# A change to a kernel

A Trainium2 kernel in raw Bass. Each change is traced through the code before it is run; then its result is given, and at the end why.

## The inputs

From the reference program:

~~~python
D_MODEL = 1024
BATCH = 1
SEQ = 512
DEPTH = 1
DEC_BATCH = 8
DEC_SEQ = 8
PAST_LEN = 2048
PAGE_SIZE = 128
NORM_EPS = 1e-6
SSM_D_INNER = 2 * D_MODEL
SSM_HEAD_DIM = 64
SSM_N_HEADS = SSM_D_INNER // SSM_HEAD_DIM
SSM_N_GROUPS = 8
SSM_D_STATE = 128
SSM_CONV_WIDTH = 4
SSM_CONV_DIM = SSM_D_INNER + 2 * SSM_N_GROUPS * SSM_D_STATE
SSM_BC_WIDTH = SSM_N_GROUPS * SSM_D_STATE
SSM_CHUNK = 128
ATTN_HEAD_DIM = 64
ATTN_N_HEADS = D_MODEL // ATTN_HEAD_DIM
ATTN_N_KV_HEADS = 4
ATTN_Q_PER_KV = ATTN_N_HEADS // ATTN_N_KV_HEADS
ATTN_Q_WIDTH = ATTN_N_HEADS * ATTN_HEAD_DIM
ATTN_KV_WIDTH = ATTN_N_KV_HEADS * ATTN_HEAD_DIM
WINDOW = 128
ROPE_THETA = 10000.0
PEER_N_KEYS = 128
PEER_N_EXPERTS = PEER_N_KEYS * PEER_N_KEYS
PEER_HEADS = 8
PEER_QUERY_DIM = 128
PEER_HALF_DIM = PEER_QUERY_DIM // 2
PEER_TOPK = 16
PEER_BLOCK = 128
IN_SPLIT_SIZES = (SSM_D_INNER, SSM_CONV_DIM, SSM_N_HEADS, ATTN_Q_WIDTH, ATTN_KV_WIDTH, ATTN_KV_WIDTH, D_MODEL, D_MODEL)
~~~

The reference program's inputs, by name, type and shape:

~~~text
x_prompt: float32 [1, 512, 1024]
x_sample: float32 [8, 8, 1024]
state_conv: float32 [1, 8, 3, 4096]
state_ssm: float32 [1, 8, 32, 64, 128]
cache_k_window: float32 [1, 8, 128, 4, 64]
cache_v_window: float32 [1, 8, 128, 4, 64]
norm_mix_w: float32 [1, 1024]
w_in: float32 [1, 1024, 9760]
conv_w: float32 [1, 4, 4096]
conv_b: float32 [1, 4096]
dt_bias: float32 [1, 32]
a_log: float32 [1, 32]
d_skip: float32 [1, 32]
ssm_norm_w: float32 [1, 2048]
w_ssm_out: float32 [1, 2048, 1024]
attn_sinks: float32 [1, 16]
w_attn_out: float32 [1, 1024, 1024]
w_out: float32 [1, 1024, 1024]
norm_ffn_w: float32 [1, 1024]
peer_w_q: float32 [1, 1024, 1024]
peer_sub_keys: float32 [1, 2, 128, 64]
peer_u: float32 [1, 16384, 1024]
peer_v: float32 [1, 16384, 1024]
norm_final_w: float32 [1024]
~~~

## The kernel

This version passes the check below. Parts that the changes do not touch are left out, as marked.

~~~python
from contextlib import ExitStack
import concourse.bass as bass
from concourse import mybir
import numpy as np
F32 = mybir.dt.float32
F32R = mybir.dt.float32r
BF16 = mybir.dt.bfloat16
U32 = mybir.dt.uint32
ALU = mybir.AluOpType
ACT = mybir.ActivationFunctionType
AX = mybir.AxisListType
P = 128
D = 1024
# ... lines 14 to 20 left out
NC = CHUNKS + 1
# ... lines 22 to 36 left out
SU = NC * NG
HALF_D = INNER // 2
WIN = 128
EXPERTS = 16384
ET = EXPERTS // P
# ... lines 42 to 48 stand in the diff
N_XBC = 1
N_GS = N_XBC + CX
N_Z = N_GS + GS_E
N_QKV = N_Z + CI
N_GT = N_QKV + 12
N_ATT = N_GT + GT_N
N_SSM = N_ATT + KD
N_SSL = N_SSM + 2 * GS_B
# ... lines 57 to 63 stand in the diff
TURNS = DT // (4 * QUADS)
BLOCKS = DT // TB
BTURNS = TURNS // BLOCKS
# ... lines 67 to 73 left out
N_LU = N_GU + BLOCKS * BLOCK_U
N_V = N_PQ + PH + ET
N_ALL = N_V + ET
U_ROUTE = 2 * PH - 2 + AHEAD_U
# ... lines 78 to 94 stand in the diff
P_SSL = P_SSM + GS_B
P_OUT = P_SSL + 2 * (KD - GS_B)
P_PQ = P_OUT + KD
P_SHIFT = N_PQ - P_PQ
# ... lines 99 to 101 left out
C_N = C_SEL + NB
# ... lines 103 to 105 left out
class Idx:
    def __init__(self, base, i=0, stride=0):
        self.b, self.i, self.s = base, i, stride
        self.par = base % 2
        if isinstance(i, int):
            base, i, stride = base + i * stride, 0, 0
        self.v = base + i * stride if stride else base
        self.half = base // 2 + i * (stride // 2) if stride else base // 2
        self.first = not stride and base < 2
        self.quart = ((self.v if isinstance(self.v, int) else self.b) - N_V) // 4 + i * (stride // 4)
def plus(n, k):
    return Idx(n.b + k, n.i, n.s)
# ... lines 118 to 124 stand in the diff
    def mark(self, ins):
        ins.then_inc(self.sem, 1)
        self.n += 1
# ... lines 128 to 131 left out
    def link(self, ins):
        self.mark(ins)
        self.wait()
    def enter(self, i, first, per):
        self.total, self.per = self.base + self.n, per
        self.base, self.n = i * per + (self.total - first * per), 0
    def leave(self, turns):
        assert self.n == self.per, (self.n, self.per)
        self.base, self.n = self.total + turns * self.per, 0
# ... lines 141 to 154 left out
def dram(t, i):
    if isinstance(i, int):
        return t[i]
    return t[bass.ds(i, 1)].rearrange("a p c -> (a p) c")
def dram3(t, i):
    if isinstance(i, int):
        return t[:, i]
    return t[:, bass.ds(i, 1)].rearrange("p a i t -> (p a) i t")
def build(nc, xT, wt, pu, pv, consts, params, fin_row, subk, conv_in, ropes, amask, smask, s_in, kct, kc, vc,
          yT, y_rows, conv_p, conv_s, ssm_p, ssm_s, kw_p, vw_p, kw_s, vw_s):
    g_dram = nc.dram_tensor("gates_dense", [P, BLOCKS, P, TB], F32).ap()
    acum_dram = nc.dram_tensor("decay_sums", [NC, NH, P], F32).ap()
    act_dram = nc.dram_tensor("activations", [ET, P, DT], F32).ap()
# ... lines 168 to 174 stand in the diff
        edge = [base]
        def region(nbytes):
            at_ = edge[0]
            edge[0] += (nbytes + 31) // 32 * 32
            assert edge[0] <= nc.sbuf_usable_end, edge[0]
            return [at_, at_ + nbytes]
        def put(reg, name, shape, dt=F32):
            size = 4 * int(np.prod(shape[1:]))
            t = nc.alloc_sbuf_tensor_at(name, shape, dt, offset=reg[0])
            reg[0] += (size + 31) // 32 * 32
            assert reg[0] <= reg[1], name
            return t
# ... lines 187 to 190 left out
            return r + [r[0]]
        raw_r, split_r = fixed(2 * 4096), fixed(4 * 4096)
        h_r = fixed(2 * 18432)
        x_r = fixed(18432)
# ... lines 195 to 200 stand in the diff
        HL = put(h_r, "h_lo", [P, KD, T], F32R)
        X = put(x_r, "x", [P, KD, T])
        C = put(misc, "consts_sb", [P, C_N])
# ... lines 204 to 214 left out
        IDX = put(misc, "row_idx", [P, ROWS_N], U32)
        SG = put(misc, "row_gate", [P, ROWS_N])
        DOT = put(misc, "row_dot", [P, ROWS_N])
# ... lines 218 to 313 left out
        TIH = put(p_r, "top_idx_head", [P, NC, 2, TOPK], U32)
# ... lines 315 to 323 left out
        PCK = put(p_r, "pick", [P, PH, TOPK], U32)
# ... lines 325 to 328 left out
        EIJ = put(p_r, "expert_parts", [P, 3, PH * TOPK])
        SUM = put(p_r, "gate_sum", [P, 2, PH])
        g_r = over(r3)
        ACCS = put(over(r3), "row_acc", [P, D])
        HSB = nc.alloc_sbuf_tensor_at("h_rows_b", [P, D], F32, offset=r3[2] + 4 * D)
        ACCB = nc.alloc_sbuf_tensor_at("row_acc_b", [P, D], F32, offset=r3[2] + 4 * D)
        OJ = [put(g_r, f"onehot_j{i}", [P, 4, P]) for i in range(QUADS)]
        AI = [put(g_r, f"onehot_i{i}", [P, 4, P]) for i in range(QUADS)]
        HS = put(g_r, "h_rows", [P, D])
        GR = [put(g_r, f"row{i}", [P, D]) for i in range(4)]
        GR += [nc.alloc_sbuf_tensor_at(f"row{i}", [P, D], F32, offset=sk_at + 4096 * (i - 4))
               for i in range(4, RING)]
        gb_r = [over(r1)[0], r2[1]]
# ... lines 342 to 351 stand in the diff
        wlo += [put(k_r, f"wlo{i}", [P, KD, P], F32R) for i in (4, 5)]
        hu_r = over(r2)
        UH = put(hu_r, "weighted_hi", [P, KD, T], F32R)
        UL = put(hu_r, "weighted_lo", [P, KD, T], F32R)
        ACH = [put(e_r, f"act_hi{i}", [P, DT], F32R) for i in range(4)]
        ACL = [put(e_r, f"act_lo{i}", [P, DT], F32R) for i in range(4)]
        GE = [put(e_r, f"gelu{i}", [P, DT]) for i in range(4)]
        G4 = [put(e_r, f"g_tiles{i}", [P, BLOCKS, 4 * TB]) for i in range(2)]
# ... lines 360 to 376 left out
        def sem(name):
            return ctx.enter_context(nc.semaphore(name))
# ... lines 379 to 383 left out
        bcast_in = [sem(f"bcast_in{i}") for i in range(4)]
        acum_copied, rows_out, e2_in, e2_ready = [
# ... lines 386 to 392 stand in the diff
            sem(n) for n in ("row_used", "dots_done", "dot_gelu", "rows_done", "rows_turned")]
        sums_ready, added, sqf_ready, tok_std = [sem(n) for n in ("sums_ready", "added", "sqf_ready", "tok_std")]
        squares_summed, inv_spread, scaled, y_half = [
            sem(n) for n in ("squares_summed", "inv_spread", "scaled", "y_half")]
        act_out = [sem(f"act_out{i}") for i in range(2)]
        g_out = [sem(f"g_out{i}") for i in range(2)]
        raw_in = [sem(f"raw_in{i}") for i in range(2)]
        stored, ssm_stored = sem("stored"), sem("ssm_stored")
        hi_done, split_ready, tile_done = sem("hi_done"), sem("split_ready"), sem("tile_done")
# ... lines 402 to 412 left out
        cb_ready, act_own, e_ready, ec_ready, ce_ready, mt_ready = [
            sem(n) for n in ("cb_ready", "act_own", "e_ready", "ec_ready", "ce_ready", "mt_ready")]
# ... lines 415 to 434 left out
            sem(n) for n in ("score_ready", "score_copied", "head_done")]
        gmax, gexp, parts_ready, parts_turned, routed = [
# ... lines 437 to 443 stand in the diff
        def _(sp):
            def load(n, src):
                if not n.first:
                    sp.wait_ge(split_ready, n.v - 1)
                sp.dma_start(raw[n.par][:, :], src).then_inc(raw_in[n.par], 16)
# ... lines 449 to 451 left out
            for k in range(2):
                load(Idx(k), dram(wt, k))
            ahead = (N_GS + 3) // 2
# ... lines 455 to 537 left out
            for b in range(SB):
                rows = slice(b * SL, (b + 1) * SL)
                sp.dma_start(kw_s[b, WIN - SL:WIN, :], ktok[rows, 2 * P:4 * P]).then_inc(stored, 16)
                sp.dma_start(vw_s[b, WIN - SL:WIN, :], VK[rows, NC, :]).then_inc(stored, 16)
            load(Idx(N_GT + 4), dram(wt, N_GT + 4))
            with sp.Fori((N_GT + 5) // 2, N_V // 2) as i:
                for k in range(2):
# ... lines 545 to 565 stand in the diff
                if k == 2:
                    sp.wait_ge(y_half, 1)
                else:
# ... lines 569 to 571 left out
        def _(pool):
            def low(n):
                slot = slot_of(n)
# ... lines 575 to 577 left out
                pool.tensor_tensor(lo, raw[n.par][:, :], hi.bitcast(F32), ALU.subtract).then_inc(split_ready, 1)
            def rows(g):
# ... lines 580 to 583 left out
                else:
                    q = g - ROWS
                    (table, s), b = ((pu, ROWS + q) if q < B_DOTS else (pv, slot_at(q))), q % RING_V
                    pool.wait_ge(row_used, ROWS if q < RING_V else g + 1 - RING_V)
# ... lines 588 to 634 left out
            for g in range(NG):
                low(Idx(N_QKV + 4 + g))
                pool.wait_ge(zsq_ready, 2 * g + 2)
                pool.tensor_tensor(SQG[:, g, :], SQG[:, g, :], TMP[g % 2][:, :], ALU.add).then_inc(zsq_added, 1)
# ... lines 639 to 665 left out
            pool.dma_start(parts_dram[:, :, :, :].rearrange("t c l s -> t c (l s)"),
                           EIJ[DT - (CHUNKS - 1) * P:DN - (CHUNKS - 1) * P, :, :]).then_inc(b_moved, 16)
            for t in range(TURNS):
                for x in range(TURN_ROWS[t]):
                    rows(RING + sum(TURN_ROWS[:t]) + x)
                if t == 0:
                    pool.wait_ge(b_moved, 16)
                    for l in range(LANES):
                        pool.dma_start(EIB[l * NB:(l + 1) * NB, :, :], parts_dram[:, :, l, :]).then_inc(b_moved, 16)
# ... lines 675 to 683 left out
        def _(pe):
            def project(n, p, xh, xl, k0=0, first=True, last=True, l0=0, parts=None, landed=0, bank=None, turn=None, free=None):
                slot = slot_of(n)
                bank = 2 * p.par if bank is None else bank
                pe.wait_ge(split_ready, n.v + 1)
                if first and not p.first:
                    pe.wait_ge(slot_used[p.par], p.half if free is None else free)
                for k in range(KD):
                    if parts is not None:
                        pe.wait_ge(parts, landed + k + 1)
# ... lines 694 to 701 left out
                mm.then_inc(tile_done, 1)
            def project_pair(n, p):
                for j in range(2):
                    pe.wait_ge(split_ready, plus(n, j).v + 1)
                for k in range(KD):
                    pe.wait_ge(h_ready, KD + k + 1)
                    for j in range(2):
                        slot, par = slot_of(plus(n, j)), plus(p, j).par
# ... lines 710 to 714 left out
                        if k == KD - 1:
                            mm.then_inc(tile_done, 1)
# ... lines 717 to 844 left out
            def project_z(m, past=None, past_at=None, new=None, new_at=(), new_from=0, cb=None):
                n = Idx(N_Z + m)
                slot = slot_of(n)
# ... lines 848 to 886 left out
            def gate_raw(n, h, ps, sem):
                slot = slot_of(n)
# ... lines 889 to 922 left out
            slot = slot_of(n)
# ... lines 924 to 1055 left out
            slot = slot_of(n)
# ... lines 1057 to 1103 left out
            def single(n):
                p, slot = plus(n, -P_SHIFT), slot_of(n)
# ... lines 1106 to 1114 left out
            def single_pair(n):
# ... lines 1116 to 1119 left out
                for k in range(KD):
                    pe.wait_ge(h_ready, 3 * KD + k + 1)
                    for j in range(2):
                        slot, p = slot_of(plus(n, j)), plus(n, j - P_SHIFT)
# ... lines 1124 to 1126 left out
                        if k == KD - 1:
                            mm.then_inc(tile_done, 1)
# ... lines 1129 to 1170 left out
            def gates(t, quads, first=False):
                for k in quads:
                    pe.wait_ge(hot_ready, t * QUADS + (k + 1))
                    pe.wait_ge(hot_act, t * QUADS + (k + 1))
                    if not first:
                        pe.wait_ge(g_copied, t * QUADS + (k + 1 - QUADS))
# ... lines 1177 to 1201 left out
            pe.wait_ge(g_copied, TURNS * QUADS)
# ... lines 1203 to 1212 left out
            def down(n, v, first=False):
                s = slot_of(n)
                b = (n.b - N_V) % 4
                pe.wait_ge(split_ready, n.v + 1)
                pe.wait_ge(act_ready, v + 1)
# ... lines 1218 to 1225 left out
                mm.then_inc(tile_done, 1)
# ... lines 1227 to 1240 left out
            pe.wait_ge(split_ready, N_ALL)
            pe.wait_ge(act_ready, ET)
            pe.wait_ge(row_used, ROWS + B_ADDS + B_DOTS)
# ... lines 1244 to 1260 left out
        def _(act):
# ... lines 1262 to 1267 left out
            def weighted_high(w0, k):
                act.activation(UH[:, k, :], X[:, k, :], ACT.Copy, scale=Q[:, w0 + k:w0 + k + 1]).then_inc(hh_ready, 1)
# ... lines 1270 to 1275 left out
            def norm_high(turn):
                for k in range(KD):
                    act.wait_ge(hn_ready, turn * KD + k + 1)
                    act.activation(HH[:, k, :], TMP[k % 2][:, :], ACT.Copy).then_inc(hh_ready, 1)
# ... lines 1280 to 1282 left out
            def high(n, lag=2):
                slot = slot_of(n)
                if slot > 3:
                    lag = n.v + 1 - N_PQ if n.v > 3 else 0
                if lag:
                    act.wait_ge(tile_done, n.v - lag + 1)
# ... lines 1289 to 1295 stand in the diff
            touch()
            for k in range(KD):
                if k % 2 == 0:
# ... lines 1299 to 1324 left out
            def fill(n, m, k, first=False):
                if not first:
                    if not (isinstance(n.v, int) and n.v == N_XBC + 2):
                        high(plus(n, 2))
                    else:
                        act.wait_ge(tile_done, n.v + 1)
# ... lines 1331 to 1333 left out
                else:
                    act.wait_ge(tile_done, N_XBC + 2)
# ... lines 1336 to 1374 left out
            act.activation(ACT_[:, SEQ:T], PS[5][0:NH, 0:NS], ACT.Copy).then_inc(acum_copied, 1)
# ... lines 1376 to 1384 left out
            def take_early(t, h):
                act.wait_ge((ga_half, tile_done)[h], (t, N_GS + t)[h] + 1)
                act.activation(early_half(t, h), PS[2 - 2 * t + h][:, 0:HT], ACT.Copy).then_inc(ga_used, 1)
# ... lines 1388 to 1400 left out
            def exps(u):
# ... lines 1402 to 1411 left out
                ins.then_inc(act_own, 1)
                act.wait_ge(act_own, u + 1)
# ... lines 1414 to 1416 left out
            def take_b(j):
# ... lines 1418 to 1422 left out
                act.activation(BTK[0:L, 2 * q:2 * q + 2, :],
                               PS[0 if c == CHUNKS and q > 1 else 3][0:L, 0:2 * P].rearrange("p (g n) -> p g n", g=2),
                               ACT.Copy).then_inc(b_taken, 1)
            def z_tile(m):
                if m >= 2:
                    act.wait_ge(yz_ready, m - 1)
                for h in range(2):
                    act.wait_ge((z_half, tile_done)[h], (m, N_Z + m)[h] + 1)
                    act.activation(TMP[m % 2][:, h * HT:(h + 1) * HT], PS[2 + h][:, 0:HT], ACT.Silu)\
                        .then_inc(zs_ready, 1)
                    if m % 2 == 0 and h == (m == 0):
                        act.wait_ge(off_ready, m + 2)
                        act.activation(PAST[:, :], past_bank(m // 2)[:, :], ACT.Copy).then_inc(past_copied, 1)
# ... lines 1436 to 1570 left out
            def gate(n, p, buf, tiles, sem=None, value=None):
                high(plus(n, 2))
                if sem is not None:
                    act.wait_ge(sem, value)
                halves(TMP[buf], p, ACT.Sigmoid).then_inc(slot_used[p.par], 1)
                for k in range(1, tiles):
                    high(plus(n, 2 + k))
            def rinv_back(g, k):
                act.dma_start(RB[k][:, :], zinv_dram[g:g + 1, :].to_broadcast([P, T]) if isinstance(g, int) else
                              zinv_dram[bass.ds(g, 1), :].to_broadcast([P, T])).then_inc(bcast_in[k], 16)
# ... lines 1581 to 1587 left out
            def gate_back(m, k):
                act.dma_start(TMP[k][:, :], dram(ga_dram, m)).then_inc(ga_back[k], 16)
# ... lines 1590 to 1632 left out
            act.wait_ge(tile_done, N_OUT)
# ... lines 1634 to 1648 left out
            def queries(n, h, k):
                high(plus(n, 2))
                act.wait_ge(score_ready, h - 1)
                halves(QP[k], plus(n, -P_SHIFT), ACT.Copy).then_inc(slot_used[n.par], 1)
            def early(n, u, ahead=False):
                p, k = plus(n, -P_SHIFT), u.par
                if ahead:
                    act.wait_ge(tile_done, n.v + 1)
                else:
                    high(plus(n, 2))
                if not u.first:
                    act.wait_ge(act_out[k], u.half * 16)
                act.activation(TMP[k][:, 0:DT], PS[2 * p.par][:, 0:DT], ACT.Gelu).then_inc(slot_used[p.par], 1)
                act.wait_ge(slot_used[p.par], p.half + 1)
                act.dma_start(dram(act_dram, u.v), TMP[k][:, 0:DT]).then_inc(act_out[k], 16)
# ... lines 1664 to 1694 left out
            def gate_exp(r, L=P):
                for k in range(ROUTE_U):
                    if k == (ROUTE_U - 2 if isinstance(r, int) else ROUTE_U // 2):
                        act.wait_ge(gmax, r + 1)
                        act.activation(EIJ[0:L, 2, :], EIJ[0:L, 2, :], ACT.Exp).then_inc(gexp, 1)
# ... lines 1700 to 1703 left out
            act.activation(HS[:, D // 2:D], PS[5][:, :], ACT.Copy).then_inc(hs_done, 1)
# ... lines 1705 to 1707 left out
            def hots(t, k):
# ... lines 1709 to 1712 left out
                ins.then_inc(act_own, 1)
                act.wait_ge(act_own, t * QUADS + (SU + k + 1))
# ... lines 1715 to 1721 left out
            def gates_out(b, buf, q):
                part = slice(q * ET // 4, (q + 1) * ET // 4)
                act.wait_ge(g_copied, (b + 1) * (BTURNS * QUADS))
                act.dma_start(dram3(g_dram, b)[:, part, :], GB[buf][:, part, :]).then_inc(g_out[buf], 16)
            def g_block(b, buf, first, base, stride, i, before, last=False):
                if not first:
                    act.wait_ge(g_out[buf], (b - buf) * 32)
                for t in range(BTURNS):
                    for k in range(QUADS):
                        act.wait_ge(g_ready, b * (BTURNS * QUADS) + (QUADS * t + k + 1))
                        out = GB[buf][:, :, 16 * t + 4 * k:16 * t + 4 * k + 4]
                        act.activation(out, PS[4 + k][:, :].rearrange("p (i t) -> p i t", t=4), ACT.Copy)\
                            .then_inc(g_copied, 1)
                        if not last or t < BTURNS - 1:
# ... lines 1736 to 1743 stand in the diff
            with act.Fori(0, BLOCKS // 2 - 1) as i:
                g_block(i * 2 + 1, 1, False, BLOCK_U, 2 * BLOCK_U, i, i * 2)
# ... lines 1746 to 1756 stand in the diff
                    gates_out(BLOCKS - 1, (BLOCKS - 1) % 2, k)
                if k == 3:
                    act.wait_ge(rows_turned, 1)
                    act.activation(ACCS[:, 0:D // 2], PS[4][:, :], ACT.Copy)
# ... lines 1761 to 1803 stand in the diff
                        ahead(i, m, j)
            def weigh(k):
                act.activation(YO[:, k, :], X[:, k, 0:DN], ACT.Copy, scale=Q[:, Q_FIN + k:Q_FIN + k + 1])\
# ... lines 1807 to 1818 left out
            act.activation(ROW_STD, ROW_SUM, ACT.Sqrt, bias=Q[:, Q_EPS:Q_EPS + 1], scale=1.0 / D).then_inc(tok_std, 1)
# ... lines 1820 to 1829 left out
            act.activation(RINV[:, 0:DN], PS[5][:, 0:DN], ACT.Copy).then_inc(scaled, 1)
# ... lines 1831 to 1838 left out
        def _(dve):
# ... lines 1840 to 1847 left out
            def split(hi, lo, src):
                own.link(dve.tensor_copy(hi, src))
                return dve.tensor_tensor(lo, src, hi.bitcast(F32), ALU.subtract)
            def norm_h(turn, src, w0, scale_first):
# ... lines 1852 to 1854 left out
                for k in range(KD + 1):
# ... lines 1856 to 1860 left out
                    if k:
                        dve.wait_ge(hh_ready, done + k)
                        dve.tensor_tensor(HL[:, k - 1, :], TMP[(k - 1) % 2][:, :], HH[:, k - 1, :].bitcast(F32),
                                          ALU.subtract).then_inc(h_ready, 1)
                    if k in (1, (4, 2)[turn]):
                        scale_first(int(k > 1))
            def weighted_low(turn, w0, k):
                dve.wait_ge(hh_ready, k + (2 * turn * KD + 1))
                w = Q[:, w0 + k:w0 + k + 1] if isinstance(k, int) else Q[:, bass.ds(k + w0, 1)]
                dve.scalar_tensor_tensor(at(UL, k), at(X, k), w, at(UH, k).bitcast(F32),
                                         ALU.mult, ALU.subtract).then_inc(h_ready, 1)
            def add_square(turn, k):
# ... lines 1873 to 1876 left out
                dve.tensor_tensor(s[1], s[1], s[0], ALU.add).then_inc(sq_added, 1)
# ... lines 1878 to 1889 left out
            def scale_tile(j):
                dve.wait_ge(tile_done, j + 1)
# ... lines 1892 to 2260 left out
            def merge(n, p, m, k, sem, value):
                dve.wait_ge(tile_done, n.v + 1)
# ... lines 2263 to 2268 left out
                split(at(MH, m), at(ML, m), TMP[k][:, :]).then_inc(merged, 1)
# ... lines 2270 to 2282 left out
            def residual(i, k):
                n, p = Idx(N_OUT + k, i, 2), Idx(P_OUT + k, i, 2)
                dve.wait_ge(tile_done, n.v + 1)
                x = at(X, i * 2 + k)
                halves(p, x, x, ALU.add).then_inc(slot_used[p.par], 1)
# ... lines 2288 to 2304 left out
            def scale_query(j):
                n, p = Idx(N_PQ + j), Idx(P_PQ + j)
                dve.wait_ge(tile_done, n.v + 1)
                halves(p, QP[j], RINV, ALU.mult).then_inc(slot_used[p.par], 1)
            norm_h(1, X, Q_FFN, scale_query)
            def head(i, k):
# ... lines 2311 to 2313 left out
                for c in range(NC):
# ... lines 2315 to 2317 left out
                    idx = [TIH[0:L, c, j, :] for j in range(2)]
# ... lines 2319 to 2355 left out
            def route(c):
# ... lines 2357 to 2370 left out
                for h0 in range(0, PH, 2):
                    src = [CMB[0:L, h0 + j, :] for j in range(2)]
                    val = [BST[0:L, h0 + j, :] for j in range(2)]
                    idx = [PCK[0:L, h0 + j, :] for j in range(2)]
# ... lines 2375 to 2391 left out
                dve.tensor_tensor(gates, BST[0:L, :, :], BST[0:L, :, 0:1].to_broadcast([L, PH, TOPK]),
                                  ALU.subtract).then_inc(gmax, 1)
# ... lines 2394 to 2405 left out
                for s in range(2):
# ... lines 2407 to 2412 left out
                    own.link(dve.tensor_tensor(OHS[0:L, :, :, :], OHT[0:L, :, :, 0:TOPK // 2],
                                               OHT[0:L, :, :, TOPK // 2:TOPK], ALU.add))
                    own.link(dve.tensor_reduce(EIJ[0:L, s, :], OHS[0:L, :, :, :].rearrange(
                        "p h k a -> p (h k) a"), AX.X, ALU.add))
                dve.wait_ge(gexp, 1 if isinstance(c, int) and c == CHUNKS else c + 2)
# ... lines 2418 to 2428 stand in the diff
            sparse_rows()
            route(0).then_inc(parts_ready, 1)
            with dve.Fori(1, CHUNKS) as c:
                own.enter(c, 1, 65)
                route(c).then_inc(parts_ready, 1)
                own.leave(CHUNKS - 1)
            take_turned(CHUNKS - 1)
            dve.wait_ge(routed, CHUNKS)
            def one_hots(t, quads, first=False):
                for k in quads:
                    if not first:
                        dve.wait_ge(g_ready, t * QUADS + (k + 1 - QUADS))
# ... lines 2441 to 2449 left out
                    ins.then_inc(hot_ready, 1)
            def row_dot(s, b, landed, hs=HS):
                row = GR[b]
                dve.wait_ge(row_in[b], landed * 16 + 16)
                dve.scalar_tensor_tensor(row[:, :], row[:, :], 1.0, hs[:, :], ALU.mult, ALU.mult,
                                         accum_out=DOT[:, s:s + 1]).then_inc(row_used, 1)
            def low(n):
                slot = slot_of(n)
# ... lines 2458 to 2460 left out
                dve.tensor_tensor(lo, raw[slot][:, :], hi.bitcast(F32), ALU.subtract).then_inc(split_ready, 1)
# ... lines 2462 to 2471 left out
            for t in range(TURNS):
                if t == 1:
                    dve.wait_ge(split_ready, N_GU + 2)
                hot_turn(t, first=t == 0)
                if t == 5:
                    dve.wait_ge(b_moved, 16 * (LANES + 1))
                    own.mark(dve.tensor_tensor(
# ... lines 2479 to 2486 stand in the diff
                b = x % RING_V
                landed = len(range(b, ROWS, RING)) * 16 + 16
                landed = q // RING_V * 16 + landed if isinstance(q, int) else i * 32 + (x // RING_V * 16 - 16 + landed)
                if isinstance(q, int) and q < B_DOTS:
                    dve.wait_ge(row_in[b], landed)
                    dve.scalar_tensor_tensor(GR[b][:, :], GR[b][:, :], 1.0, HSB[:, :], ALU.mult, ALU.mult,
                                             accum_out=DOT[:, ROWS + q:ROWS + q + 1]).then_inc(row_used, 1)
                    return
                dve.wait_ge(row_in[b], landed)
                own.wait()
                if isinstance(q, int):
                    s, acc = slot_at(q), ACCB if B_ADDS <= q < B_ADDS + B_DOTS else ACCS
                    w = RW[:, s:s + 1]
                else:
                    w, acc = RW[:, bass.ds(q - 2 * B_DOTS, 1)], ACCS
                if first:
                    dve.tensor_scalar(acc[:, :], GR[b][:, :], w, None, ALU.mult).then_inc(row_used, 1)
                else:
# ... lines 2505 to 2517 stand in the diff
                    dve.wait_ge(split_ready, N_LU + 2)
                if j >= 2:
# ... lines 2520 to 2522 left out
            dve.wait_ge(row_used, ROWS)
            dve.nop(nofuse=True).then_inc(dots_done, 1)
# ... lines 2525 to 2532 stand in the diff
            dve.wait_ge(hs_done, 2)
            def down_steps(q, n_q):
                for q in range(q, q + n_q):
                    if q == B_ADDS:
# ... lines 2537 to 2560 stand in the diff
                dve.wait_ge(sums_ready, d + 1)
                dve.tensor_tensor(X[:, d, 0:DN], X[:, d, 0:DN], PS[d][:, 0:DN], ALU.add).then_inc(added, 1)
            def sum_squares(d):
                dve.wait_ge(sqf_ready, d + 1)
                own.wait()
                own.mark(dve.tensor_tensor(SQF[:, 0, 0:DN], SQF[:, 0, 0:DN], SQF[:, d, 0:DN], ALU.add))
# ... lines 2567 to 2587 left out
def kernel(x_prompt, x_sample, state_conv, state_ssm, cache_k_window, cache_v_window,
# ... lines 2589 to 2594 left out
    arr = {}
# ... lines 2596 to 2611 left out
    for m in range(KD):
        t += [tile(win, o_gs + m * P)] * (m >= GS_B) + [tile(ws[:D], m * P), tile(ws[D:], m * P)]
    t += tiles(wo, 0, KD)
    q = tiles(wpq, 0, PH)
    u = np.asarray(peer_u)[0].reshape(ET, P, KD, P).transpose(0, 3, 2, 1).reshape(ET, P, D)
    t += q[0:2]
    for h in range(PH):
        t += [u[2 * h:2 * h + 2]] + q[h + 2:h + 3]
# ... lines 2620 to 2626 stand in the diff
    c[:, C_TRI:C_TRI + P] = r[:, None] <= r
    s, same = np.arange(NS), np.arange(NS)[:, None] // SL == np.arange(NS) // SL
    c[:NS, C_BTRI:C_BTRI + NS] = (s[:, None] <= s) & same
# ... lines 2630 to 2633 left out
    c[:, C_SEL:C_SEL + NB] = r[:, None] % NB == np.arange(NB)
    arr["consts"] = c
# ... lines 2636 to 2680 left out
    for n in names:
        arr[n] = np.ascontiguousarray(arr[n])
        args.append(nc.dram_tensor(n, arr[n].shape, F32, kind="ExternalInput").ap())
    for n, shape in outs.items():
        args.append(nc.dram_tensor(n, shape, F32, kind="ExternalOutput").ap())
# ... lines 2686 to 2700 left out
~~~

## The check

Each version is built for the chip and then run in the instruction-level simulator with its race detector on. The run must end, and the outputs must be finite and agree with the reference within bounds. A version can fail by a data race, a semaphore race, a deadlock, NaN or inf, wrong values, a read of memory that it has not written, or a refusal by the build. The simulator fills memory that was never written with NaN and refuses most reads of bytes that still belong to an earlier tile. The race detector takes semaphore waits and drains, with what follows from them, as order. Queue order serves between TensorE's matmuls and transposes, except in the row-tile case below; on another engine it does not order a compute instruction's write after an earlier compute instruction's read, whatever the distance. It also counts as data races, when nothing orders them, two engines on one PSUM bank and 32-partition quadrant, reads included; two matmuls from different row tiles of one tiling mode into one bank and quadrant; and two Pool instructions in which different Q7 cores both read or both write the same 16 partitions, the cores being counted from each operand's start partition. A wait on an engine's compute instruction covers its earlier compute instructions. Most reads of SBUF or PSUM bytes last written under another tensor's name are refused, padding included.

## Change 1, to the kernel above

~~~diff
--- before.py
+++ after.py
@@ -42,7 +42,7 @@
 PH, TOPK = 8, 16
 STAIR = ((0, 2, 16), (2, 2, 8), (4, 4, 4), (8, 8, 2))
 CAND = sum(n * m for _, n, m in STAIR)
-TB = 48
+TB = 32
 EPS = 1e-6
 NEG = -1e30
 N_DT = 0
@@ -57,7 +57,7 @@
 N_OUT = N_SSL + 3 * (KD - GS_B)
 N_PQ = N_OUT + KD
 DN = 448
-NB = 16
+NB = 32
 LANES = P // NB
 DT = DN - NB
 QUADS = 4
@@ -78,17 +78,21 @@
 U_GU = U_ROUTE + NC * ROUTE_U
 U_LU = U_GU + BLOCKS * BLOCK_U
 LATE_U = ET - U_LU
+ACT_HOTS = SU + TURNS * QUADS
 SPARE = (2, 3, N_PQ + 2, N_PQ + 3)
 RING = 6
-RING_V = 5
+RING_V = 6
 ROWS = P
 ROWS_A = ROWS
 ROWS_N = ROWS + P // LANES
 TURN_ROWS = [4 - (t % 4 == 3 and t < 24) for t in range(TURNS)]
 ROWS_G = sum(TURN_ROWS)
 B_DOTS = P // LANES
-B_ADDS = 25
+B_ADDS = B_DOTS + 9
 STEPS = B_DOTS + ROWS_N
+QUAD_STEPS = STEPS // (ET // 4)
+AT_STEP = [0, 1, 3, 4, 6]
+FIRST_BODY = 7
 P_DT, P_XBC, P_QKV = N_DT, N_XBC, N_GS
 P_ATT = P_QKV + 12
 P_SSM = P_ATT + KD
@@ -118,7 +122,7 @@
 def slot_of(n):
     if isinstance(n.v, int) and n.v in SPARE:
         return 4 + n.v % 2
-    return n.b % 2 if n.b < N_V else (2, 3, 1, 0)[(n.b - N_V) % 4]
+    return n.b % 2 if n.b < N_V else (2, 3, 0, 1)[(n.b - N_V) % 4]
 class Chain:
     def __init__(self, eng, sem):
         self.eng, self.sem, self.base, self.n = eng, sem, 0, 0
@@ -168,7 +172,7 @@
     parts_dram = nc.dram_tensor("b_parts", [NB, 3, LANES, P // LANES], F32).ap()
     zinv_dram = nc.dram_tensor("group_roots", [NG, T], F32).ap()
     ga_dram = nc.dram_tensor("gates_raw", [GS_E + GT_N, P, T], F32).ap()
-    v_tiles = pv.rearrange("(i p) c -> i p c", p=P)
+    v_pairs = pv.rearrange("(m p a) c -> m p (a c)", p=P, a=2)
     ctx = ExitStack()
     with ctx:
         base = (nc.sbuf_base + 63) // 64 * 64
@@ -195,6 +199,7 @@
         r1, r2, r3 = fixed(36864), fixed(36864), fixed(36864)
         misc = [edge[0], nc.sbuf_usable_end]
         raw = [put(raw_r, f"raw{i}", [P, D]) for i in range(2)]
+        pairs = [nc.alloc_sbuf_tensor_at("raw_pair0", [P, 2 * D], F32, offset=raw_r[2])]
         whi = [put(split_r, f"whi{i}", [P, KD, P], F32R) for i in range(2)]
         wlo = [put(split_r, f"wlo{i}", [P, KD, P], F32R) for i in range(2)]
         HH = put(h_r, "h_hi", [P, KD, T], F32R)
@@ -342,10 +347,11 @@
         GB = [put(gb_r, f"g_block{i}", [P, P, TB]) for i in range(2)]
         EJT = nc.alloc_sbuf_tensor_at("expert_turned", [P, 4, SEQ], F32, offset=r2[2] + 28672)
         HB = nc.alloc_sbuf_tensor_at("h_b", [P, KD, P], F32, offset=r2[2] + 20480)
-        EIB = nc.alloc_sbuf_tensor_at("expert_parts_b", [P, 3, P // LANES], F32, offset=r2[2] + 28672 - 256)
+        EIB = nc.alloc_sbuf_tensor_at("expert_parts_b", [P, 3, P // LANES], F32, offset=r2[2] + 28672 - 512)
         e_r = [over(r1)[0], r2[1]]
         whi += [put(e_r, f"whi{i}", [P, KD, P], F32R) for i in (2, 3)]
         wlo += [put(e_r, f"wlo{i}", [P, KD, P], F32R) for i in (2, 3)]
+        pairs.append(nc.alloc_sbuf_tensor_at("raw_pair1", [P, 2 * D], F32, offset=e_r[0]))
         raw += [put(e_r, f"raw{i}", [P, D]) for i in (2, 3)]
         k_r = [r3[2] + 12288, r3[1]]
         whi += [put(k_r, f"whi{i}", [P, KD, P], F32R) for i in (4, 5)]
@@ -386,7 +392,7 @@
             sem(n) for n in ("acum_copied", "rows_out", "e2_in", "e2_ready")]
         cache_in = [sem(f"cache_in{i}") for i in range(SB // 2)]
         gated_in = [sem(f"gated_in{i}") for i in range(4)]
-        v_in = [sem(f"v_in{i}") for i in range(4)]
+        v_in = [sem(f"v_in{i}") for i in range(2)]
         row_in = [sem(f"row_in{i}") for i in range(RING)]
         picks_ready, hs_ready, hs_done, b_moved = [sem(n) for n in ("picks_ready", "hs_ready", "hs_done", "b_moved")]
         row_used, dots_done, dot_gelu, rows_done, rows_turned = [
@@ -437,7 +443,7 @@
             sem(n) for n in ("gmax", "gexp", "parts_ready", "parts_turned", "routed")]
         hot_ready, g_ready, g_copied = sem("hot_ready"), sem("g_ready"), sem("g_copied")
         hot_act = sem("hot_act")
-        act_ready = sem("act_ready")
+        act_ready, act_gated = sem("act_ready"), sem("act_gated")
         y_done, rinv_ready = sem("y_done"), sem("rinv_ready")
         block = ctx.enter_context(nc.Block())
         @block.sync
@@ -545,21 +551,40 @@
                     n = Idx(k, i, 2)
                     load(n, dram(wt, n.v))
             load(Idx(N_V - 1), dram(wt, N_V - 1))
-            def load_v(n, v):
-                sp.dma_start(raw[slot_of(n)][:, :], dram(v_tiles, v)).then_inc(v_in[slot_of(n)], 16)
+            def load_v(b, m):
+                sp.dma_start(pairs[1 - b][:, :], dram(v_pairs, m)).then_inc(v_in[1 - b], 16)
+            def load_gates(k, v):
+                sp.dma_start(G4[k][:, :, :], g_dram[:, :, bass.ds(v, 4), :].rearrange("p b a t -> p b (a t)"))\
+                    .then_inc(gated_in[0], 16)
+            def load_act(j, v):
+                sp.dma_start(GE[j][:, :], dram(act_dram, v)).then_inc(gated_in[j], 16)
             sp.wait_ge(hot_ready, TURNS * QUADS)
             for b in range(2):
                 sp.wait_ge(g_out[b], 64 * ((BLOCKS + 1 - b) // 2))
-            for j in range(2):
-                load_v(Idx(N_V + j), j)
-            for j in range(2, 4):
-                sp.wait_ge(split_ready, N_V + j - 3)
-                load_v(Idx(N_V + j), j)
-            with sp.Fori(1, ET // 4) as i:
-                for j in range(4):
-                    n = Idx(N_V + j, i, 4)
-                    sp.wait_ge(split_ready, n.v - 3)
-                    load_v(n, i * 4 + j)
+            load_v(0, 0)
+            load_gates(0, 0)
+            for j in range(4):
+                load_act(j, j)
+            sp.wait_ge(split_ready, N_V)
+            load_v(1, 1)
+            for k in range(2):
+                sp.wait_ge(act_out[k], 16 * (ET // 2))
+            def load_next(i, v, k, j):
+                n = Idx(N_V + 4 * k + j, i, 8)
+                sp.wait_ge(act_ready, v - 3)
+                if j == 0:
+                    load_gates(k, v)
+                load_act(j, v)
+                sp.wait_ge(split_ready, n.v - 2)
+                load_v(j // 2, i * 4 + (2 * k + j // 2))
+                sp.wait_ge(act_ready, v - 2)
+                load_act(j + 1, v + 1)
+            for j in (0, 2):
+                load_next(0, 4 + j, 1, j)
+            with sp.Fori(1, ET // 8) as i:
+                for k in range(2):
+                    for j in (0, 2):
+                        load_next(i, i * 8 + (4 * k + j), k, j)
             sp.wait_ge(rows_done, 3)
             sp.dma_start(y_rows, YR[:, :]).then_inc(stored, 16)
             for k in (0, 3, 2, 6):
@@ -1289,7 +1314,7 @@
                 if n.b < N_V:
                     act.wait_ge(raw_in[n.par], n.half * 16 + 16)
                 else:
-                    act.wait_ge(v_in[slot], n.quart * 16 + 16)
+                    act.wait_ge(v_in[slot // 2], n.quart * 16 + 16)
                 act.activation(whi[slot][:, :, :].rearrange("p k c -> p (k c)"), raw[n.par if n.b < N_V else slot][:, :], ACT.Copy)\
                     .then_inc(hi_done, 1)
             act.wait_ge(setup, 1)
@@ -1736,8 +1761,9 @@
                             hots(b * BTURNS + (t + 1), k)
                         if k % 2 == 0:
                             continue
-                        if before is not None and t < 2:
-                            gates_out(before, 1 - buf, 2 * t + k // 2)
+                        if before is not None and t == 0:
+                            for q in (k - 1, k):
+                                gates_out(before, 1 - buf, q)
                         x = base + 2 * t + k // 2
                         early(Idx(N_GU + x, i, stride), Idx(U_GU + x, i, stride))
             g_block(0, 0, True, 0, 0, 0, None)
@@ -1746,11 +1772,9 @@
                 g_block(i * 2 + 2, 0, False, 2 * BLOCK_U, 2 * BLOCK_U, i, i * 2 + 1)
             for b in (BLOCKS - 2, BLOCKS - 1):
                 g_block(b, b % 2, False, b * BLOCK_U, 0, 0, b - 1, last=b == BLOCKS - 1)
-            def load_gates(k, v):
-                act.dma_start(G4[k][:, :, :], g_dram[:, :, bass.ds(v, 4), :].rearrange("p b a t -> p b (a t)"))\
-                    .then_inc(gated_in[0], 16)
-            def load_act(j, v):
-                act.dma_start(GE[j][:, :], dram(act_dram, v)).then_inc(gated_in[j], 16)
+            def act_hi(j, v):
+                act.wait_ge(act_gated, v + 1)
+                act.activation(ACH[j][:, :], GE[j][:, :], ACT.Copy).then_inc(act_own, 1)
             for k in range(LATE_U - 6):
                 early(Idx(N_LU + k), Idx(U_LU + k))
                 if k < 4:
@@ -1761,43 +1785,31 @@
                     act.activation(ACCS[:, D // 2:D], PS[5][:, :], ACT.Copy)
                     act.activation(HSB[:, 0:D // 2], PS[6][:, :], ACT.Copy)
                     act.activation(HSB[:, D // 2:D], PS[7][:, :], ACT.Copy).then_inc(hs_done, 1)
-            for b in range(2):
-                act.wait_ge(g_out[b], 64 * ((BLOCKS + 1 - b) // 2))
-            act.wait_ge(hot_ready, TURNS * QUADS)
             for j in range(4):
                 k = LATE_U - 6 + j
                 early(Idx(N_LU + k), Idx(U_LU + k))
-                if j == 0:
-                    load_gates(0, 0)
-                load_act(j, j)
             for k in range(2):
                 early(Idx(N_V - 2 + k), Idx(ET - 2 + k))
             act.wait_ge(dots_done, 1)
             act.activation(DGE[:, 0:ROWS], DOT[:, 0:ROWS], ACT.Gelu).then_inc(dot_gelu, 1)
-            for j in range(2, 4):
+            for j in range(4):
+                if j > 1:
+                    high(Idx(N_V + j), lag=j + 1)
+                act_hi(j, j)
+            for j in range(4, 8):
                 high(Idx(N_V + j), lag=4)
-            for k in range(2):
-                act.wait_ge(act_out[k], 16 * (ET // 2))
-            for j in range(4):
-                act.wait_ge(act_ready, j + 1)
-                if j == 0:
-                    load_gates(1, 4)
-                load_act(j, j + 4)
-                high(Idx(N_V + 4 + j), lag=4)
+                act_hi(j - 4, j)
             act.dma_start(FIN[:, :], fin_row.to_broadcast([P, D])).then_inc(small_in, 16)
             def ahead(i, m, j):
-                act.wait_ge(act_ready, i * 8 + (4 + 4 * m + j + 1))
-                if j == 0:
-                    load_gates(m, i * 8 + (8 + 4 * m))
-                load_act(j, i * 8 + (8 + 4 * m + j))
                 high(Idx(N_V + 8 + 4 * m + j, i, 8), lag=4)
+                act_hi(j, i * 8 + (8 + 4 * m + j))
             for i in range(3):
                 for m in range(2):
                     for j in range(4):
-                        ahead(i, m, j)
-                        if (i, m, j) == (2, 0, 0):
+                        if (i, m, j) == (2, 1, 0):
                             act.wait_ge(row_used, ROWS + B_DOTS)
                             act.activation(DGE[:, ROWS:ROWS_N], DOT[:, ROWS:ROWS_N], ACT.Gelu).then_inc(dot_gelu, 1)
+                        ahead(i, m, j)
             with act.Fori(3, ET // 8 - 1) as i:
                 for m in range(2):
                     for j in range(4):
@@ -2418,11 +2430,18 @@
                 own.link(dve.tensor_reduce(SUM[0:L, 0, :], gates, AX.X, ALU.add))
                 own.link(dve.reciprocal(SUM[0:L, 1, :], SUM[0:L, 0, :]))
                 return dve.tensor_tensor(gates, gates, bc(SUM[0:L, 1, :], TOPK), ALU.mult)
+            def row_index(at_, parts):
+                idx, tmp = IDX[:, at_], DOT[:, at_]
+                own.link(dve.tensor_copy(idx, parts[:, 0, :]))
+                own.link(dve.tensor_scalar(idx, idx, 1, None, ALU.bitwise_and))
+                own.link(dve.tensor_copy(tmp, idx))
+                own.link(dve.scalar_tensor_tensor(tmp, tmp, 0.5 - P // 2, parts[:, 1, :], ALU.mult, ALU.add))
+                own.link(dve.scalar_tensor_tensor(tmp, parts[:, 0, :], float(P // 2), tmp, ALU.mult, ALU.add))
+                own.mark(dve.tensor_scalar(idx, tmp, 2.0, None, ALU.mult))
             def sparse_rows():
                 own.mark(dve.tensor_copy(STEP[:, :], iota[:, 0:TOPK]))
                 own.link(route(CHUNKS))
-                own.mark(dve.scalar_tensor_tensor(IDX[:, 0:ROWS], EIJ[:, 0, :], float(P), EIJ[:, 1, :],
-                                                  ALU.mult, ALU.add))
+                row_index(slice(0, ROWS), EIJ)
                 dve.tensor_copy(SG[:, 0:ROWS], EIJ[:, 2, :]).then_inc(picks_ready, 1)
                 own.wait()
                 dve.wait_ge(picks_ready, 1)
@@ -2479,8 +2498,7 @@
                         HB[:, :, :].rearrange("p k (l t) -> p k l t", l=LANES),
                         HH[:, :, DT:DN].bitcast(F32).unsqueeze(2).to_broadcast([P, KD, LANES, NB]),
                         HL[:, :, DT:DN].bitcast(F32).unsqueeze(2).to_broadcast([P, KD, LANES, NB]), ALU.add))
-                    own.mark(dve.scalar_tensor_tensor(IDX[:, ROWS:ROWS_N], EIB[:, 0, :], float(P), EIB[:, 1, :],
-                                                      ALU.mult, ALU.add))
+                    row_index(slice(ROWS, ROWS_N), EIB)
                     own.wait()
                     dve.tensor_copy(SG[:, ROWS:ROWS_N], EIB[:, 2, :]).then_inc(picks_ready, 1)
             def row_step(q, x, i=0, first=False):
@@ -2505,13 +2523,14 @@
                     dve.scalar_tensor_tensor(acc[:, :], GR[b][:, :], w, acc[:, :],
                                              ALU.mult, ALU.add).then_inc(row_used, 1)
                 dve.wait_ge(row_used, q + (ROWS + 1))
-            def acts(b, k, n, first=False):
+            def gated(b, k, n):
                 dve.wait_ge(gated_in[b], n.quart * 32 + 32 if b == 0 else n.quart * 16 + 16)
                 ge = GE[b][:, :].rearrange("p (b t) -> p b t", b=BLOCKS)
-                own.link(dve.tensor_tensor(ge, ge, G4[k][:, :, b * TB:(b + 1) * TB], ALU.mult))
-                if not first:
-                    dve.wait_ge(tile_done, n.v - 3)
-                split(ACH[b][:, :], ACL[b][:, :], GE[b][:, :]).then_inc(act_ready, 1)
+                dve.tensor_tensor(ge, ge, G4[k][:, :, b * TB:(b + 1) * TB], ALU.mult).then_inc(act_gated, 1)
+            def act_low(b, n):
+                dve.wait_ge(act_own, n.v + (ACT_HOTS + 1 - N_V))
+                dve.tensor_tensor(ACL[b][:, :], GE[b][:, :], ACH[b][:, :].bitcast(F32), ALU.subtract)\
+                    .then_inc(act_ready, 1)
             late = ROWS - ROWS_G
             for j in range(LATE_U):
                 if j == 2:
@@ -2525,8 +2544,9 @@
             for b in range(2):
                 dve.wait_ge(g_out[b], 64 * ((BLOCKS + 1 - b) // 2))
             for j in range(4):
+                gated(j, 0, Idx(N_V + j))
                 low(Idx(N_V + j))
-                acts(j, 0, Idx(N_V + j), first=True)
+                act_low(j, Idx(N_V + j))
             dve.wait_ge(dot_gelu, 1)
             dve.wait_ge(dots_done, 1)
             own.link(dve.tensor_tensor(RW[:, 0:ROWS], DGE[:, 0:ROWS], SG[:, 0:ROWS], ALU.mult))
@@ -2537,24 +2557,24 @@
                         dve.wait_ge(dot_gelu, 2)
                         own.link(dve.tensor_tensor(RW[:, ROWS:ROWS_N], DGE[:, ROWS:ROWS_N], SG[:, ROWS:ROWS_N], ALU.mult))
                     row_step(q, q, first=q == B_ADDS)
-            for v in range(1, 10):
+            for v in range(1, 2 * FIRST_BODY):
                 for j in range(4):
                     n = Idx(N_V + 4 * v + j)
+                    gated(j, v % 2, n)
                     low(n)
-                    acts(j, v % 2, n)
-                    down_steps(5 * (v - 1) + j, 1 + j // 3)
-            with dve.Fori(5, ET // 8) as i:
-                own.enter(i, 5, 16)
+                    act_low(j, n)
+                    down_steps(QUAD_STEPS * (v - 1) + AT_STEP[j], AT_STEP[j + 1] - AT_STEP[j])
+            with dve.Fori(FIRST_BODY, ET // 8) as i:
                 for m in range(2):
                     for j in range(4):
                         n = Idx(N_V + 4 * m + j, i, 8)
+                        gated(j, m, n)
                         low(n)
-                        acts(j, m, n)
-                        for x in range(j, j + 1 + j // 3):
-                            x = 5 * m + x
-                            row_step(i * 10 + (x - 5), x, i)
-                own.leave(ET // 8 - 5)
-            down_steps(STEPS - 5, 5)
+                        act_low(j, n)
+                        for x in range(AT_STEP[j], AT_STEP[j + 1]):
+                            x = QUAD_STEPS * m + x
+                            row_step(i * (2 * QUAD_STEPS) + (x - QUAD_STEPS), x, i)
+            down_steps(STEPS - QUAD_STEPS, QUAD_STEPS)
             own.wait()
             dve.nop(nofuse=True).then_inc(rows_done, 1)
             def add_dense(d):
@@ -2620,7 +2640,8 @@
     t += [u[2 * PH:]]
     arr["wt"] = np.concatenate(t, 0)
     assert len(arr["wt"]) == N_V
-    arr["pu"], arr["pv"] = np.asarray(peer_u)[0], np.asarray(peer_v)[0]
+    arr["pu"], arr["pv"] = [np.asarray(w)[0].reshape(ET // 2, 2, P, D).transpose(0, 2, 1, 3).reshape(EXPERTS, D)
+                            for w in (peer_u, peer_v)]
     c = np.zeros((P, C_N), f)
     r = np.arange(P)
     c[:, C_ID:C_ID + P] = r[:, None] == r
~~~

### Trace

1. Hunks in order.
- `TB` 48→32, `NB` 16→32: `LANES`, `DT`, `TURNS`, `BLOCKS`, `B_DOTS`, `STEPS` follow.
- New `ACT_HOTS`, `QUAD_STEPS`, `AT_STEP`, `FIRST_BODY`; `RING_V` 6; `B_ADDS = B_DOTS + 9`.
- `slot_of` order (2,3,0,1).
- `v_pairs`; new names `raw_pair0`, `raw_pair1` over the bytes of `raw0/1` and `raw2/3`; `EIB` starts 512 bytes below `EJT`.
- `v_in` two semaphores; new `act_gated`.
- SP: `load_v` writes `pairs`; `load_gates` and `load_act` move from ACT to SP.
- `high` waits on `v_in[slot // 2]`; `gates_out` all at `t == 0`; new `act_hi` on ACT; ACT waits on `g_out`, `hot_ready`, `act_out`, `act_ready` removed.
- DVE: `row_index`, `gated`, `act_low`, new step loops.
- Host: `pu`, `pv` rows permuted.

2. Constants. `LANES` = 4, `DT` = 416, `TURNS` = 26, `BLOCKS` = 13, `BTURNS` = 2, `B_DOTS` = 32, `ROWS_N` = 160, `STEPS` = 192, `QUAD_STEPS` = 192 // 32 = 6 = `AT_STEP[4]`, `B_ADDS` = 41. With `BTURNS` = 2, `x = base + 2 * t + k // 2` spans 4 values per block; the definition of `BLOCK_U` is left out. `BLOCKS` stays odd (9→13): `Fori(0, 5)` covers blocks 1..10, the tail 11 and 12, so all 13 are met once.

3. Space. `EIB` is 3·32·4 = 384 bytes, inside the 512 gap; `HB` ends at r2+24576, below r2+28160. `GB` is 2·128·32·4 = 32768 bytes from r1, shorter than before. In `e_r` (73728 bytes): whi/wlo 16384, raw 8192, twelve tiles of 416·4 = 1664 bytes = 19968, `G4` 2·13·128·4 = 13312; total 57856, with lines 360 to 376 left out. `raw_pair1` is placed at `e_r[0]` after the four puts, offset 16384, which is where `raw2` starts; `raw_pair0` at `raw_r[2]` is 8192 bytes, the size of `raw_r`. Addresses coincide with the raw tiles.

4. Who writes the V tiles, under which name? The only V load is now `sp.dma_start(pairs[1 - b][:, :], dram(v_pairs, m))`. `load_v(0, 0)` writes 8192 bytes per partition as `raw_pair1`. The reader in `high` is unchanged: `raw[n.par if n.b < N_V else slot][:, :]`. For n = `N_V`, `slot_of` gives 2, the wait is `v_in[1]` ≥ 16, met by `load_v(0, 0)`, and the activation reads tensor `raw2`. No line in the new SP block writes `raw[2]` or `raw[3]`; the old `load_v` that did is deleted, and `load` writes only `raw[n.par]`, slots 0 and 1. So the last writer of those bytes is the DMA under `raw_pair1`. The check states that most reads of bytes last written under another tensor's name are refused. This read is refused on every schedule that reaches it. It is issued in `early(Idx(N_V - 2), ...)` through `high(plus(n, 2))`. The DVE `low` reads `raw[slot][:, :]` with the same mismatch, later.

5. Is that read reached? Earlier new code: `row_index(slice(0, ROWS), EIJ)`. `tensor_copy` f32→u32 into `IDX`, `bitwise_and` with 1 on a u32 SBUF tile on DVE, copy into `DOT` (written before read), each step linked by `own.link`. Value: i·64 + j − 63.5·par, doubled: 128·i + 2j − 127·par. For i = 2m + a the host row is m·256 + 2j + a; i = 1, j = 0 gives 128 − 127 = 1, i = 2, j = 3 gives 262 = 256 + 6. They agree; the largest, i = j = 127, gives 16383, in bounds. Whether the builder accepts the immediate `1` on a u32 bitwise op is not printed. The `own.enter(c, 1, 65)` loop takes its base from the running count, so five more links shift nothing. Later writes of `DOT` by `row_dot` follow `own.wait()` after the last mark.

6. Does `load_v(0, 0)` overwrite live bytes? `raw_pair1` spans r1+16384..24576, inside `GB[1]` (16384..32768). SP first waits `g_out[0]` ≥ 64·7 = 448 and `g_out[1]` ≥ 64·6 = 384: seven even blocks and six odd, four DMAs each. That is every read of `GB`. `G4` and `GE` start at r1+37888, inside r2, over `HB` (r2+20480 = 57344 overlaps the tail of `G4[1]`, ending 57856) and below `EIB`; `G4[1]` is first loaded after `act_ready` ≥ 1, far past turn 5, though the PE read of `HB` is left out. `GE[0..3]` span 37888..44544, clear of `HB`.

7. Deadlock before the read? SP reaches the V block after `load(Idx(N_V - 1))`, which waits `split_ready` ≥ `N_V` − 2. That needs `high(N_V − 3)`, issued from `early(N_V − 5)`, before `high(N_V)` on ACT. The `gates_out` for block 12 is issued at `k < 4` of the late loop, also earlier. SP then issues `load_v(0, 0)` with no further wait. `high(N_V)` first waits `tile_done` ≥ `N_V` − 1, needing `split_ready` ≥ `N_V` − 1, from `high(N_V − 2)` already issued. No cycle.

8. Removed ACT waits. `g_out` and `hot_ready` now stand on SP ahead of `load_gates(0, 0)`; `act_out` stands on SP ahead of `load_next`. `load_act(0..3)` reads `act_dram[0..3]` before the `act_out` waits: ACT waited `act_out[k]` ≥ `u.half * 16` many tiles earlier, then incremented `g_copied` and issued the `g_out` DMAs that SP waits on, so order follows. `high(N_V)` writes `whi[2]` over `GB[0]`; it waits `v_in[1]`, which follows SP's `g_out` waits.

9. `gates_out` at `t == 0`: four DMAs of block b − 1 from `GB[1 - buf]`, each after `g_copied` ≥ b·8. Block b + 1 waits `(b + 1 - buf) * 32`: block 2 waits 64, block 3 waits 64, full counts.

10. Remaining places. `gated_in[0]` counts 32 per quad: `load_next(0, 4, 1, 0)` waits `act_ready` ≥ 1, after DVE passed 32. `v_in[1]` second load waits `split_ready` ≥ `N_V` + 2, tiles `N_V`, `N_V`+1 done; j = 2 waits `N_V` + 4 for pair 0. `act_hi` overwrites `ACH[j]` after `high(lag=4)` waits `tile_done` ≥ n − 3, the tile four back. `act_low` waits `ACT_HOTS` + v + 1, matching `SU + TURNS * QUADS` increments. Steps: v = 1..13 cover 0..77, the loop from i = 7 starts at 84 − 6 = 78 and ends at 185, the tail covers 186..191. All of this lies after the read in step 4.

11. Weighing. The certain fault is step 4: `high(N_V)` reads `raw2` whose bytes were last written as `raw_pair1`. Steps 5 to 9 show no printed race or hang ahead of it; a build refusal in `row_index` is possible but not shown. The forecast is a refused read of another tensor's bytes.

Verdict before the run: it reads memory that it has not written, or goes out of bounds (chance of passing: 10 in 100).

### Result

The version read memory that it had not written, or went out of bounds.

~~~text
RuntimeError: Attempt to read data for sbuf tensor raw2_225 (id: 182) accessed memory that's potentially conflicting with
  - raw_pair1_224 (line 354, 
~~~

## Trying a fix

Step 4 found this fault. The message's `raw2_225` is the tensor `high(Idx(N_V))` reads; `raw_pair1_224`, created at line 354 before the text is cut, is the `load_v` destination. The same slip stands in DVE's `low` and for slots 0, 1 and 3; both readers need halves of `pairs`.

~~~diff
--- before.py
+++ after.py
@@ -354,4 +354,5 @@
         pairs.append(nc.alloc_sbuf_tensor_at("raw_pair1", [P, 2 * D], F32, offset=e_r[0]))
         raw += [put(e_r, f"raw{i}", [P, D]) for i in (2, 3)]
+        v_raw = [pairs[s // 2][:, s % 2 * D:(s % 2 + 1) * D] for s in range(4)]
         k_r = [r3[2] + 12288, r3[1]]
         whi += [put(k_r, f"whi{i}", [P, KD, P], F32R) for i in (4, 5)]
@@ -1316,5 +1317,6 @@
                 else:
                     act.wait_ge(v_in[slot // 2], n.quart * 16 + 16)
-                act.activation(whi[slot][:, :, :].rearrange("p k c -> p (k c)"), raw[n.par if n.b < N_V else slot][:, :], ACT.Copy)\
+                src = raw[n.par][:, :] if n.b < N_V else v_raw[slot]
+                act.activation(whi[slot][:, :, :].rearrange("p k c -> p (k c)"), src, ACT.Copy)\
                     .then_inc(hi_done, 1)
             act.wait_ge(setup, 1)
@@ -2478,5 +2480,6 @@
                 hi = whi[slot][:, :, :].rearrange("p k c -> p (k c)")
                 lo = wlo[slot][:, :, :].rearrange("p k c -> p (k c)")
-                dve.tensor_tensor(lo, raw[slot][:, :], hi.bitcast(F32), ALU.subtract).then_inc(split_ready, 1)
+                src = raw[slot][:, :] if n.b < N_V else v_raw[slot]
+                dve.tensor_tensor(lo, src, hi.bitcast(F32), ALU.subtract).then_inc(split_ready, 1)
             def hot_turn(t, first=False):
                 s = sum(TURN_ROWS[:t])
~~~

Both V readers now name the tensor the DMA wrote. Slots 2 and 3 take the halves of `pairs[1]`, slots 0 and 1 those of `pairs[0]`, matching `v_in[slot // 2]` and the row pairing in `v_pairs`. No byte, space total or count moves. The run had stopped at the first V read, so the new gate, activation and row-step order is untested. Its printed counts agree; left-out lines keep some risk. Chance of passing: 80 in 100.

The patched version passed the check.

The pass confirms the naming fault and bears out the later order that the forecast called untested; the patched version was not run on a chip. `v_raw` points at the same bytes as the old tiles and no wait moves, so the program does the same and only the check falls quiet. Nothing of the change is given up. In the printed lines `raw2` and `raw3` stay only as space. No run tested either reader's hunk alone.

## Why change 1 failed

The rule is the check's own: most reads of bytes last written under another tensor's name are refused, even at the same address. Before the change `load_v` wrote `raw[slot_of(n)]`, the very name that `high` and `low` read. By the code, the read follows the full DMA count on `v_in[1]` at identical addresses, so only the checker objects; no chip run is shown.

The trace in hindsight. The name comparison in step 4 decided it. Step 6 is loose in "`G4` and `GE` start at r1+37888": that is where `GE` starts, and `G4` follows at 37888 + 6656 = 44544. Step 7 leaves out that SP also waits `hot_ready` ≥ `TURNS * QUADS` = 104 before `load_v(0, 0)`; the run reached the read, so that wait was met. The first run settles step 5's doubt: the build accepts the immediate `1` in `bitwise_and`. The patched version keeps the waits of steps 7 to 10 unchanged, and its pass bears them out in the simulator. Steps 2, 3 and 6 rested on left-out lines (`BLOCK_U`, the rest of `e_r`, the PE read of `HB`).

To carry over. When a change moves a write to a new tensor laid over existing SBUF tiles, as the wider DMA does here, this check needs most later reads of those bytes to name the tensor last written, or a slice of it, and not the old tile at the same address.
